# A change to a kernel

A Trainium2 kernel in Tile. Each change is traced through the code before it is run; then its result is given, and at the end why.

## The inputs

From the reference program:

~~~python
D_MODEL = 1024
BATCH = 1
SEQ = 1024
DEPTH = 2
DEC_BATCH = 1
DEC_SEQ = 64
PAST_LEN = 256
CHUNK = 64
N_MIXERS = 2
N_POOL = (DEPTH + 1) // 2
N_HGRN = DEPTH // 2
POOL_WINDOWS = (2, 4, 8, 16)
POOL_GROUPS = len(POOL_WINDOWS)
POOL_GW = D_MODEL // POOL_GROUPS
POOL_CACHE = min(max(POOL_WINDOWS) - 1, PAST_LEN)
HG_HEAD_DIM = 128
HG_HEADS = D_MODEL // HG_HEAD_DIM
D_FF = 2816
CONV_W = 3
EPS = 1e-6
kernel_name = 'pool_hgrn2_convffn_stream_step'
F32 = jnp.float32
_drawn_inputs = setup_inputs
def setup_inputs(seed: int = 0) -> dict:
    key = jax.random.key(seed)
    ks = jax.random.split(key, 18)
    n = jax.random.normal
    D, F = D_MODEL, D_FF
    return {
        'x_prompt': n(ks[0], (BATCH, SEQ, D), F32),
        'x_sample': n(ks[1], (DEC_BATCH, DEC_SEQ, D), F32),
        'state_pool': n(ks[2], (N_POOL, DEC_BATCH, POOL_CACHE, D), F32),
        'state_hgrn': 0.5 * n(ks[3], (N_HGRN, DEC_BATCH, HG_HEADS, HG_HEAD_DIM, HG_HEAD_DIM), F32),
        'state_ffn_conv': n(ks[4], (DEPTH, DEC_BATCH, CONV_W - 1, F), F32),
        'norm_mix_g': 1.0 + 0.02 * n(ks[5], (DEPTH, D), F32),
        'pool_w': n(ks[6], (N_POOL, POOL_GROUPS, POOL_GW, POOL_GW), F32) * POOL_GW ** -0.5,
        'pool_scale': 1.0 + 0.1 * n(ks[7], (N_POOL, D), F32),
        'hgrn_w_in': n(ks[8], (N_HGRN, D, 4 * D), F32) * D ** -0.5,
        'hgrn_lb_logits': 0.1 * n(ks[9], (DEPTH, D), F32),
        'hgrn_norm_g': 1.0 + 0.02 * n(ks[10], (N_HGRN, D), F32),
        'hgrn_w_out': n(ks[11], (N_HGRN, D, D), F32) * D ** -0.5,
        'norm_ffn_g': 1.0 + 0.02 * n(ks[12], (DEPTH, D), F32),
        'ffn_w_up': n(ks[13], (DEPTH, D, 2 * F), F32) * D ** -0.5,
        'ffn_conv_w': n(ks[14], (DEPTH, CONV_W, F), F32) * CONV_W ** -0.5,
        'ffn_conv_b': 0.01 * n(ks[15], (DEPTH, F), F32),
        'ffn_w_down': n(ks[16], (DEPTH, F, D), F32) * F ** -0.5,
        'norm_out_g': 1.0 + 0.02 * n(ks[17], (D,), F32),
    }
def setup_inputs(seed=0):
    import zlib
    import numpy as np
    out = dict(_drawn_inputs(seed))
    spreads = {}
    factors = {'hgrn_norm_g': 7.268, 'ffn_conv_b': 8.0, 'norm_out_g': 2.871}
    for name, (base, spread) in spreads.items():
        noise = np.random.default_rng([zlib.crc32(name.encode()), seed]).standard_normal(out[name].shape)
        drawn = base * np.exp(spread * noise) if base else spread * noise
        out[name] = __import__('jax').numpy.asarray(drawn.astype(out[name].dtype))
    for name, factor in factors.items():
        out[name] = (out[name] * factor).astype(out[name].dtype)
    return out
~~~

## The kernel

This version passes the check below. Parts that the changes do not touch are left out, as marked.

~~~python
from contextlib import ExitStack
import numpy as np
import concourse.bass as bass
import concourse.tile as tile
from concourse import mybir
from concourse._compat import with_exitstack
F32 = mybir.dt.float32
F32R = mybir.dt.float32r
I32 = mybir.dt.int32
U8 = mybir.dt.uint8
AF = mybir.ActivationFunctionType
ALU = mybir.AluOpType
AX = mybir.AxisListType
P = 128
D = 1024
ND = 8
NF = 22
H = 8
# ... lines 19 to 31 stand in the diff
NS = 64
CH = [(0, 384, 0), (384, 384, 0), (768, 256, 64)]
# ... lines 34 to 40 stand in the diff
PG_CW = 72
PG_CB = PG_CW + 2 * 3 * NF
PG_HIST = PG_CB + 2 * NF
PG_N = PG_HIST + 2 * 2 * NF
@with_exitstack
def trunk_kernel(ctx: ExitStack, tc: tile.TileContext, xtok, xs_tok, hist_tok, xf, par, gmix, pw, winm, ident_in,
                 masks_in, w_up, w_dn, w_in, w_out, s0, y_out, npool, nhg, nconv):
    nc = tc.nc
    PSUM = bass.MemoryType.PSUM
# ... lines 50 to 58 stand in the diff
    sp = sp_ctx.enter_context(tc.tile_pool(name="sp", bufs=1))
    pA = ctx.enter_context(tc.tile_pool(name="pA", bufs=3, space=PSUM))
    pB = ctx.enter_context(tc.tile_pool(name="pB", bufs=5, space=PSUM))
    def bankA(nm):
        return pA.tile([P, 512], F32, name=nm, tag="A")
    def bankB(nm):
# ... lines 65 to 124 stand in the diff
            self.make, self.prio, self.deps, self.tail = make, prio, list(deps), tail
            self.gen, self.ready, self.done, self.value = None, 0.0, None, None
            tasks.append(self)
        def when(self):
            t = self.ready
            for d, lag in self.deps:
                if d.done is None:
                    return None
                t = max(t, d.done + lag)
            return t
    def fill(t):
        n = int(t / 0.22)
        if n > 0:
            ps = bankB("fill")
# ... lines 139 to 145 stand in the diff
                if w is None:
                    continue
                if w <= now and (best is None or t.prio < best.prio):
                    best = t
                if soon is None or w < soon[0]:
                    soon = (w, t)
            if best is None:
                fill(min(soon[0] - now, now_max - now))
                now, best = soon
# ... lines 155 to 163 left out
    def mmc(n, passes=1):
        return passes * (n / 2.4 + 2.5) / 1e3
# ... lines 166 to 170 left out
    nc.scalar.activation(act0, act0, AF.Exp)
    prm = cons.tile([P, PG_N], F32, name="prm")
    ncv = [cons.tile([P, NF, 4], F32, name=f"ncv{l}") for l in range(2)]
# ... lines 174 to 179 stand in the diff
        return prm[:, base + i:base + i + 1]
    def rstd(ss, nb, nm):
        t = tiny.tile([P, 3, 4], F32, name=f"nt_{nm}", tag="newton")
        m, y, a = (t[:, i, :nb] for i in range(3))
        nc.vector.tensor_scalar(m, ss[0], 1.0 / ss[1], EPS, op0=ALU.mult, op1=ALU.add)
# ... lines 185 to 192 left out
        nc.vector.tensor_tensor(a, a, m, op=ALU.mult)
        nc.vector.scalar_tensor_tensor(y, a, 1.875, y, op0=ALU.add, op1=ALU.mult)
        return y
    def blocks(c):
        n = NCOL[c]
        return [(b * P, min(P, n - b * P)) for b in range((n + P - 1) // P)]
# ... lines 199 to 211 stand in the diff
            with tc.issue_after(last.ins):
                for d in range(ND):
                    nc.scalar.activation(x[c][:, d, :], x[c][:, d, :], AF.Copy, scale=col(gbase, d))
# ... lines 215 to 220 stand in the diff
            nc.tensor.transpose(pt[:w, i * P:(i + 1) * P], acc[:, o:o + w], ident)
        ss = tiny.tile([P, 4], F32, name=f"ss_{nm}", tag="ss")
        full = sum(1 for _, w in blk if w == P)
        if full < len(blk):
            nc.vector.memset(ss[:, :len(blk)], 1.0)
        nc.vector.tensor_reduce(ss[:, :full], pt[:, :full * P].rearrange("p (b f) -> p b f", f=P), axis=AX.X, op=ALU.add)
        for i, (o, w) in enumerate(blk):
            if w < P:
                nc.vector.tensor_reduce(ss[:w, i:i + 1], pt[:w, i * P:(i + 1) * P], axis=AX.X, op=ALU.add)
        r = rstd((ss[:, :len(blk)], D), len(blk), nm)
        yield 0.11 * len(blk), N_RSTD[kind]
# ... lines 232 to 239 stand in the diff
                on_pool = c < 2 or d in (2, 5)
                eng, r_ = (nc.gpsimd, rs) if on_pool else (nc.vector, pr)
                eng.tensor_tensor(x[c][:, d, :], x[c][:, d, :], r_[:, :n], op=ALU.mult)
                if c < 2 and d % 2 or c == 2 and (d % 2 == 0 or d == ND - 1):
# ... lines 244 to 254 stand in the diff
        nc.vector.tensor_tensor(lbt[:, 0], lg[:, 0], lg[:, 1], op=ALU.max)
        nc.vector.tensor_tensor(lbt[:, 1], lg[:, 0], lbt[:, 0], op=ALU.subtract)
        nc.vector.tensor_tensor(lbt[:, 2], lg[:, 1], lbt[:, 0], op=ALU.subtract)
        nc.scalar.activation(lbt[:, 1:3], lbt[:, 1:3], AF.Exp)
        nc.vector.tensor_tensor(lbt[:, 3], lbt[:, 1], lbt[:, 2], op=ALU.add)
        nc.vector.reciprocal(lbt[:, 3], lbt[:, 3])
        nc.vector.tensor_tensor(lbt[:, 1], lbt[:, 1], lbt[:, 3], op=ALU.mult)
        nc.vector.tensor_tensor(lbt[:, 2], lbt[:, 2], lbt[:, 3], op=ALU.mult)
# ... lines 263 to 269 stand in the diff
        toks.append(lst + ([(-1, NS)] if nsmp else []))
    def token_sums(c):
        lst = []
        for i, (t, w) in enumerate(toks[c]):
            if c == 1 and i < 2:
                xt = x[2].rearrange("p d n -> p (d n)")[:, i * D:(i + 1) * D]
            else:
                xt = sp.tile([P, D], F32, name=f"xt{t}", tag="xt", bufs=4)
            if t < 0:
                rows, k, var = NS, NS + 15, 2
                nc.sync.dma_start(xt[:NS], xs_tok)
                ld = nc.sync.dma_start(xt[NS:k], hist_tok)
            else:
                rows, var = (w, 1) if t == 0 else (w + 16, 0)
                k = rows
                ld = nc.sync.dma_start(xt[:rows], xtok[t + w - rows:t + w])
            lst.append((t, w, xt, rows, k, var))
        if c == 0:
# ... lines 288 to 294 stand in the diff
        for i, (t, w, xt, rows, k, var) in enumerate(lst):
            junk = hn_lo[c].rearrange("p d n -> p (d n)")[:, (i % 2) * D:(i % 2 + 1) * D]
            if c == 0 and i % 2:
                nc.vector.tensor_tensor_reduce(junk[:rows], xt[:rows], xt[:rows], 1.0, 0.0, ALU.mult, ALU.add, ss[:rows, i:i + 1])
            else:
                nc.scalar.activation(junk[:rows], xt[:rows], AF.Square, accum_out=ss[:rows, i:i + 1])
        if c == 0:
            nc.sync.dma_start(x[c], xf[c])
        else:
# ... lines 304 to 310 stand in the diff
            with tc.issue_after(ld.ins):
                load_ready()
        return lst, ss
        yield
    def pool_diffs(c, lst, ss):
        n, npmt = NCOL[c], CH[c][1]
        r = rstd((ss[:, :len(lst)], D), len(lst), f"p{c}")
        wr = []
        for i, (t, w, xt, rows, k, var) in enumerate(lst):
            if t < 0:
                continue
            wt = sp.tile([P, 4 * TW], F32, name=f"wr{t}", tag="wr", bufs=4)
            if i % 2:
                nc.scalar.activation(wt[:rows], wm[var][:rows], AF.Copy, scale=r[:rows, i:i + 1])
            else:
# ... lines 326 to 332 stand in the diff
                    nc.vector.scalar_tensor_tensor(xt[:rows], xt[:rows], r[:rows, i:i + 1], gB[:rows], op0=ALU.mult, op1=ALU.mult)
                    nc.scalar.dma_start(npool[1], xt[49:64])
                elif t == SEQ - 64:
                    nc.vector.scalar_tensor_tensor(gB[64:80], xt[64:80], r[64:80, i:i + 1], gB[64:80], op0=ALU.mult, op1=ALU.mult)
                    nc.scalar.dma_start(npool[0], gB[65:80])
        yield 0.0, L_WR[c]
        def diffs(d):
            pd = bankB(f"pd{c}_{d}")
            o = 0
            for i, (t, w, xt, rows, k, var) in enumerate(lst):
                wt = wm[var] if t < 0 else wr[i]
                nc.tensor.matmul(pd[:, o:o + w], xt[:k, d * P:(d + 1) * P], wt[:k, d // 2 * TW:d // 2 * TW + w], start=True, stop=True)
                o += w
            g = col(PG_MIX0, d)
            nc.scalar.activation(hn_hi[c][:, d, :npmt], pd[:, :npmt], AF.Copy, scale=g)
            nc.vector.scalar_tensor_tensor(hn_lo[c][:, d, :npmt], pd[:, :npmt], g, hn_hi[c][:, d, :npmt].bitcast(F32), op0=ALU.mult, op1=ALU.subtract)
            if npmt < n:
                split(hn_hi[c][:, d, npmt:], hn_lo[c][:, d, npmt:], pd[:, npmt:n], nc.vector)
        for d in range(ND):
            diffs(d)
            yield len(lst) * mmc(TW, 4), 0.0
        if c == 2:
            sp_ctx.close()
    def pool_mix(c):
# ... lines 357 to 471 stand in the diff
            nc.scalar.copy(masks[:, :, i * MW:(i + 1) * MW], mraw[:, :3 * MW].rearrange("p (l t) -> p l t", l=3))
        return
        yield
    def buf(nm, tag, bufs=2, w=NMAX):
        return gp.tile([P, w], F32, name=nm, tag=tag, bufs=bufs)
    S = {}
    def proj(h, c, stage, out, ks):
        n = NCOL[c]
# ... lines 480 to 496 stand in the diff
                nc.vector.tensor_tensor(q[:, NMAX:NMAX + n], q[:, NMAX:NMAX + n], ps[:, :n], op=ALU.mult)
                out["q"] = q
            elif k == 1:
                f = buf(f"f{h}_{c}", "f")
                kk = buf(f"k{h}_{c}", "k")
                nc.scalar.activation(f[:, :n], ps[:, :n], AF.Sigmoid)
                nc.scalar.activation(kk[:, :n], ps[:, :n], AF.Sigmoid, scale=-1.0)
                nc.scalar.activation(f[:, :n], f[:, :n], AF.Identity, bias=lbt[:, 4, h:h + 1], scale=lbt[:, 5, h:h + 1])
# ... lines 505 to 511 stand in the diff
                gt = buf(f"gt{h}_{c}", "gt")
                nc.scalar.activation(gt[:, :n], ps[:, :n], AF.Sigmoid)
                nc.vector.tensor_tensor(gt[:, :n], gt[:, :n], ps[:, :n], op=ALU.mult)
                out["gt"] = gt
            yield mmc(n, 3), 0.0
    def core(h, c, pr, stage):
# ... lines 518 to 524 left out
        nm = f"{h}_{c}"
        if smp:
            S[("s", h)] = gp.tile([P, P], F32, name=f"S0_{h}", tag="S0")
            nc.sync.dma_start(S[("s", h)], s0[h])
        def to_tokens(dst, src, nm2):
            pt = bankB(nm2)
            for i, (o, w) in enumerate(blk):
                nc.tensor.transpose(pt[:w, i * P:(i + 1) * P], src[:, o:o + w], ident)
# ... lines 533 to 545 stand in the diff
                lev = len(tl) - 1
                m = (n if lev < 6 else so) >> (lev + 1)
                o = sum(a.shape[-1] for a in tl[1:])
                two = tl[-1][:, :2 * m].rearrange("p (m two) -> p m two", two=2)
                nc.vector.tensor_tensor(tp[:, o:o + m], two[:, :, 0], two[:, :, 1], op=ALU.mult)
                tl.append(tp[:, o:o + m])
# ... lines 552 to 561 left out
        for lev in range(3):
            totals(2 * lev + 1)
            hh = 4 ** lev
# ... lines 565 to 585 left out
            for i, ps in enumerate(pls):
                r, num = blk[2 * i][1], min(2, nb - 2 * i)
                dst = at[:r, 2 * i * P:2 * i * P + num * r].rearrange("p (b m w) -> p b m w", b=num, w=4 * hh)
                src = ps[:r, :num * 3 * r // 2].rearrange("p (b e m w) -> p b e m w", b=num, e=2, w=3 * hh)
# ... lines 590 to 612 left out
        kt = slot(f"kt{nm}", "hr", 2)
# ... lines 614 to 636 left out
        stage[0] = 3
        yield nb * mmc(P, 4), LAT_STATE
# ... lines 639 to 645 stand in the diff
            if old[i] is not None:
                nc.tensor.matmul(po[:w, fs], qq[:, o:o + w], old[i], start=False, stop=True)
        for i, (o, w) in enumerate(blk):
# ... lines 649 to 655 stand in the diff
        stage[0] = 4
        yield nb * mmc(P, 8), LAT_RMS
        while "gt" not in pr:
            yield 0.0, 0.2
        gt = pr["gt"]
# ... lines 661 to 665 left out
        oh = slot(f"ogh{nm}", f"hh{c}", 2, F32R, n)
        ol = slot(f"ogl{nm}", f"hl{c}", 2, F32R, n)
        split(oh, ol, ogr[:, :n], nc.vector)
        stage[0] = 5
        yield nb * 0.109, 0.0
# ... lines 671 to 686 stand in the diff
    cores, outs, tail, stages = [], [], [], []
    for h in range(H):
        for c in range(3):
            main[0] += 1
            deps = [(start, 0.0)]
# ... lines 692 to 700 left out
            first = Task(lambda h=h, c=c, st2=st2, out=out: proj(h, c, st2, out, range(NK)), main[0], deps)
            prev = Task(lambda h=h, c=c, st2=st2, out=out: proj(h, c, st2, out, range(NK, 4)), main[0], [(first, 0.0)])
            cores.append(Task(lambda h=h, c=c, out=out, st=st: core(h, c, out, st), 100 + h * 3 + c, [(first, LAT_START)]))
            if h % 2:
                pair = [cores[-4], cores[-1]]
                deps = [(cores[-1], LAT_OG[h == H - 1])]
                if outs:
                    deps.append((outs[-1], 0.0))
# ... lines 709 to 718 stand in the diff
        for t in range(TW):
            for s in range(t - win + 1, t + 1):
                wm[s + 16, 0, g, t] += np.float32(1.0 / win)
                if s >= 0:
                    wm[s, 1, g, t] += np.float32(1.0 / min(win, t + 1))
# ... lines 724 to 777 left out
        return nc.dram_tensor(name, shape, F32, kind="ExternalOutput").ap()
# ... lines 779 to 794 left out
~~~

## The check

Each version is built for the chip and then run in the instruction-level simulator with its race detector on. The run must end, and the outputs must be finite and agree with the reference within bounds. A version can fail by a data race, a semaphore race, a deadlock, NaN or inf, wrong values, a read of memory that it has not written, or a refusal by the build. The simulator fills memory that was never written with NaN and refuses most reads of bytes that still belong to an earlier tile. Tile gives a tile its slot at its first write; tiles of one tag take their slots in the order in which the code first writes them, while other ready work may be reordered; a deadlock over slots is found when the kernel is built. The race detector takes semaphore waits and drains, with what follows from them, as order. Queue order serves between TensorE's matmuls and transposes, except in the row-tile case below; on another engine it does not order a compute instruction's write after an earlier compute instruction's read, whatever the distance. It also counts as data races, when nothing orders them, two engines on one PSUM bank and 32-partition quadrant, reads included; two matmuls from different row tiles of one tiling mode into one bank and quadrant; and two Pool instructions in which different Q7 cores both read or both write the same 16 partitions, the cores being counted from each operand's start partition. A wait on an engine's compute instruction covers its earlier compute instructions. Most reads of SBUF or PSUM bytes last written under another tensor's name are refused, padding included.

## Change 1, to the kernel above

~~~diff
--- before.py
+++ after.py
@@ -19,13 +19,14 @@
 EPS = 1e-6
 LAT_LEVEL, LAT_COPY, LAT_STATE, LAT_RMS, LAT_START, LAT_DIAG, LAT_LAST = 3.21, 1.44, 1.7, 8.95, 0.77, 1.94, 1.54
 LAT_OG = (5.59, 2.06)
-L_HID, L_PD = 6.36, 0.01
+L_HID, L_PD = 8.5, 0.01
 L_TOK, L_WR = (1.84, 7.56, 15.25), (0.5, 6.74, 6.97)
 T_FILL = 6.3
 N_SUM = (3.73, 5.0, 7.29, 3.53)
 N_RSTD = (5.22, 6.22, 6.06, 6.57)
 N_STEP = (0.6, 1.62, 1.34, 0.0)
 N_END = (-7.13, -6.74, -4.0, 0.0)
+L_MIX = (1.1, 1.1, 2.2, 4.4)
 NK = 3
 MW = 3 * P // 2
 SEQ = 1024
@@ -34,7 +35,9 @@
 NCOL = [a + b for _, a, b in CH]
 NMAX = 384
 TW = 96
-NW = 6
+HW_ = D // 2
+NR, NR_G = 8, 3
+NRAW = 6
 SLOT = NMAX + 4
 WINS = (2, 4, 8, 16)
 PG_MIX0, PG_MIX1, PG_FFN0, PG_FFN1, PG_OUT, PG_PSC, PG_GN, PG_L0, PG_L1 = (8 * i for i in range(9))
@@ -50,9 +53,8 @@
     cons = ctx.enter_context(tc.tile_pool(name="cons", bufs=1))
     xp = ctx.enter_context(tc.tile_pool(name="xp", bufs=1))
     hnp = ctx.enter_context(tc.tile_pool(name="hnp", bufs=1))
-    rawp = ctx.enter_context(tc.tile_pool(name="rawp", bufs=1))
-    wp = ctx.enter_context(tc.tile_pool(name="wp", bufs=NW))
-    tmp = ctx.enter_context(tc.tile_pool(name="tmp", bufs=2))
+    rawp = ctx.enter_context(tc.tile_pool(name="rawp", bufs=NRAW))
+    wp = ctx.enter_context(tc.tile_pool(name="wp", bufs=1))
     wk = ctx.enter_context(tc.tile_pool(name="wk", bufs=1))
     tiny = ctx.enter_context(tc.tile_pool(name="tiny", bufs=2))
     sp_ctx = ExitStack()
@@ -65,60 +67,104 @@
         return pB.tile([P, 512], F32, name=nm, tag="B")
     queue = []
     loaded = {}
-    def q_add(key, src):
-        queue.append((key, src))
-    order, dead = [], set()
+    places = {}
+    free = [(i, False) for i in range(NR)]
     def load_ready(most=None):
-        while queue and (len(order) < NW or order[-NW] in dead) and (most is None or len(order) < most):
-            key, src = queue.pop(0)
-            i = len(order)
-            order.append(key)
-            hi = wp.tile([P, D], F32R, name=f"whi{i}", tag="whi")
-            lo = wp.tile([P, D], F32R, name=f"wlo{i}", tag="wlo")
-            if i in (1, 3, 5):
-                raw = sp.tile([P, D], F32, name=f"raw{i}", tag="raw2")
-            else:
-                raw = rawp.tile([P, D], F32, name=f"raw{i}", tag="raw")
-            nc.sync.dma_start(raw, src)
-            nc.scalar.copy(hi, raw)
-            for o in range(0, D, D // 2):
-                cs = slice(o, o + D // 2)
-                nc.gpsimd.tensor_tensor(lo[:, cs], raw[:, cs], hi[:, cs].bitcast(F32), op=ALU.subtract)
+        while queue and (most is None or len(loaded) < most):
+            ph, key, make = queue[0]
+            own = [p for p in free if p[1]] if ph == "g" else []
+            p = own[0] if own else next((p for p in free if not p[1]), None)
+            if p is None:
+                return
+            free.remove(p)
+            queue.pop(0)
+            places[key] = p
+            i, extra = p
+            pool = gp if extra else wp
+            nm = "_".join(str(k) for k in key)
+            hi = pool.tile([P, HW_], F32R, name=f"whi{nm}", tag=f"whi{i}", bufs=1)
+            lo = pool.tile([P, HW_], F32R, name=f"wlo{nm}", tag=f"wlo{i}", bufs=1)
+            src = make(nm)
+            nc.scalar.copy(hi, src)
+            nc.gpsimd.tensor_tensor(lo, src, hi.bitcast(F32), op=ALU.subtract)
             loaded[key] = (hi, lo)
+    def raw_block(nm, src, i):
+        raw = rawp.tile([P, HW_], F32, name=f"raw{nm}", tag="raw")
+        nc.sync.dma_start(raw, src[:, i * HW_:(i + 1) * HW_])
+        return raw
+    def q_unit(ph, key, src, halves=(0, 1)):
+        for i in halves:
+            queue.append((ph, key + (i,), lambda nm, i=i: raw_block(nm, src, i)))
+    PARTS = {"a11": (0,), "a12": (1,), "a21": (2,), "a22": (3,), "a5": (0, 1, ALU.add), "a2": (2, 3, ALU.add),
+             "a1": (0, 3, ALU.add), "a7": (1, 3, ALU.subtract), "a6": (2, 0, ALU.subtract)}
+    def q_mix(key, gate, val, part):
+        bs = PARTS[part]
+        def make(nm):
+            t = [raw_block(f"{nm}_{b}", (gate, val)[b // 2], b % 2) for b in bs[:2]]
+            if len(t) > 1:
+                nc.vector.tensor_tensor(t[0], t[0], t[1], op=bs[2])
+            return t[0]
+        queue.append(("f", key + (part,), make))
     def drop(*keys):
-        dead.update(keys)
+        for k in keys:
+            p = places.pop(k)
+            if not p[1] or mix["g"]:
+                free.append(p)
         load_ready()
+    def both(*key):
+        return key + (0,), key + (1,)
     def get(key):
         return loaded[key]
+    def unit(key, o):
+        return loaded[key + (o // HW_,)], slice(o % HW_, o % HW_ + P)
     def need(*keys):
         while any(k not in loaded for k in keys):
             yield 0.0, 0.5
-    def mm3(ps, w, wsl, a_hi, a_lo, first, last):
-        nc.tensor.matmul(ps, w[0][:, wsl], a_hi, start=first, stop=False)
-        nc.tensor.matmul(ps, w[0][:, wsl], a_lo, start=False, stop=False)
-        nc.tensor.matmul(ps, w[1][:, wsl], a_hi, start=False, stop=last)
+    def mm3(ps, w, wsl, a_hi, a_lo, first, last, more=False):
+        nc.tensor.matmul(ps, w[0][:, wsl], a_hi, start=first, stop=False, skip_group_check=more)
+        nc.tensor.matmul(ps, w[0][:, wsl], a_lo, start=False, stop=False, skip_group_check=more)
+        nc.tensor.matmul(ps, w[1][:, wsl], a_hi, start=False, stop=last, skip_group_check=more)
     def split(hi, lo, src, lo_eng):
         nc.scalar.copy(hi, src)
         lo_eng.tensor_tensor(lo, src, hi.bitcast(F32), op=ALU.subtract)
-    def ffn_units(l, js):
-        for j in js:
-            q_add(("up", l, j), w_up[l, j])
-            q_add(("up", l, NF + j), w_up[l, NF + j])
-        for j in js:
-            q_add(("dn", l, j), w_dn[l, j])
     groups = [[2 * i, 2 * i + 1] for i in range(11)]
-    q_add(("pw", 0), pw[0])
-    q_add(("pw", 1), pw[1])
-    for g in groups:
-        ffn_units(0, g)
+    PLAIN = ("a11", "a12", "a21", "a22")
+    def ffn_units(l):
+        def mixes(j, parts, x=""):
+            for p in parts:
+                q_mix(("up" + x, l, j), w_up[l, j], w_up[l, NF + j], p)
+        def dn(js):
+            for i in range(2):
+                for j in js:
+                    q_unit("f", ("dn", l, j), w_dn[l, j], (i,))
+        for gi, (j0, j1) in enumerate(groups):
+            if gi == 0:
+                for p in ("a22", "a2", "a11", "a5", "a1"):
+                    mixes(j0, (p,))
+                    mixes(j1, (p,))
+                for j in (j0, j1):
+                    mixes(j, ("a7", "a6"))
+                for j in (j0, j1):
+                    mixes(j, PLAIN, "p")
+                continue
+            mixes(j0, ("a11", "a22", "a1", "a5", "a12", "a21"))
+            dn(groups[gi - 1])
+            mixes(j0, ("a2", "a7", "a6"))
+            if gi < len(groups) - 1:
+                mixes(j1, ("a11", "a22", "a1", "a5", "a12", "a21", "a2", "a7", "a6"))
+            else:
+                mixes(j1, ("a11", "a22", "a1", "a5", "a2", "a7", "a6", "a12", "a21"))
+        dn(groups[-1])
+    q_unit("f", ("pw", 0), pw[0])
+    q_unit("f", ("pw", 1), pw[1])
+    ffn_units(0)
     for h in range(H):
         for k in range(4):
-            q_add(("in", h, k), w_in[k, h])
+            q_unit("g", ("in", h, k), w_in[k, h])
         if h % 2:
-            q_add(("out", h - 1), w_out[h - 1])
-            q_add(("out", h), w_out[h])
-    for g in groups:
-        ffn_units(1, g)
+            q_unit("g", ("out", h - 1), w_out[h - 1])
+            q_unit("g", ("out", h), w_out[h])
+    ffn_units(1)
     tasks = []
     class Task:
         def __init__(self, make, prio, deps=(), tail=0.0):
@@ -139,7 +185,13 @@
             for _ in range(n):
                 nc.tensor.matmul(ps[:, :P], warm, warm, start=True, stop=True)
     def run(now, now_max):
+        cnt=0
         while tasks:
+            cnt+=1
+            if cnt>60000:
+                import inspect
+                msg=[(t.prio,t.done,t.gen and t.gen.gi_frame and (t.gen.gi_code.co_name,t.gen.gi_frame.f_lineno, t.gen.gi_yieldfrom and (t.gen.gi_yieldfrom.gi_code.co_name,t.gen.gi_yieldfrom.gi_frame.f_locals.get('t'),t.gen.gi_yieldfrom.gi_frame.f_lineno, t.gen.gi_yieldfrom.gi_yieldfrom and str(t.gen.gi_yieldfrom.gi_yieldfrom.gi_frame.f_locals)[:200]))) for t in tasks if t.when() is not None]
+                raise RuntimeError(str((now,msg,free,places,[q[1] for q in queue[:3]])))
             best = soon = None
             for t in tasks:
                 w = t.when()
@@ -174,6 +226,29 @@
     x = [xp.tile([P, ND, NCOL[c]], F32, name=f"x{c}") for c in range(3)]
     hn_hi = [hnp.tile([P, ND, NCOL[c]], F32R, name=f"hnhi{c}") for c in range(3)]
     hn_lo = [hnp.tile([P, ND, NCOL[c]], F32R, name=f"hnlo{c}") for c in range(3)]
+    mix = {"g": False}
+    for t, c, o in (("4", 0, 0), ("2", 0, 4), ("3", 1, 0), ("5", 1, 4)):
+        mix[t] = tuple(a[c][:, o:o + 4, :] for a in (hn_hi, hn_lo))
+    mixed = set()
+    phase_ctx = [None]
+    def phase_pool(nm):
+        if phase_ctx[0] is not None:
+            phase_ctx[0].close()
+        phase_ctx[0] = ExitStack()
+        return phase_ctx[0].enter_context(tc.tile_pool(name=nm, bufs=1, reuse_waits="tile"))
+    def open_mix(l):
+        mix["g"] = False
+        free[:] = [p for p in free if not p[1]]
+        pool = phase_pool(f"mix{l}")
+        for t in ("1", "7", "6"):
+            mix[t] = tuple(pool.tile([P, 4, NMAX], F32R, name=f"mix{l}{p}{t}") for p in ("h", "l"))
+    gp = None
+    def open_g():
+        nonlocal gp
+        gp = phase_pool("g")
+        mix["g"] = True
+        free.extend((NR + i, True) for i in range(NR_G))
+        load_ready()
     def slot(nm, tag, bufs=1, dt=F32, w=SLOT):
         return wk.tile([P, w], dt, name=nm, tag=tag, bufs=bufs)
     def col(base, i):
@@ -199,13 +274,13 @@
     def norm(c, gbase, nm, kind):
         final = kind == 3
         n = NCOL[c]
-        acc = [tmp.tile([P, NMAX], F32, name=f"acc{i}_{nm}", tag=f"acc{i}", bufs=1) for i in range(2)]
+        acc = [slot(f"acc{i}_{nm}", "ge", 3) for i in range(2)]
         for d in range(ND):
             a = acc[d % 2][:, :n]
             if d < 2:
                 nc.scalar.activation(a, x[c][:, d, :], AF.Square)
             else:
-                sq = tmp.tile([P, NMAX], F32, name=f"sq_{nm}{d}", tag="sq")
+                sq = slot(f"sq_{nm}{d}", "cv", 3)
                 last = nc.scalar.activation(sq[:, :n], x[c][:, d, :], AF.Square)
                 (nc.vector if kind == 0 or final and c == 2 or d % 2 else nc.gpsimd).tensor_tensor(a, a, sq[:, :n], op=ALU.add)
         if final:
@@ -215,6 +290,7 @@
         yield 0.0, N_SUM[kind]
         a0, acc = acc
         nc.vector.tensor_tensor(acc[:, :n], acc[:, :n], a0[:, :n], op=ALU.add)
+        acc = acc[:, :n]
         pt = bankB(f"nps_{nm}")
         blk = blocks(c)
         for i, (o, w) in enumerate(blk):
@@ -232,8 +308,11 @@
         pr = bankB(f"nr_{nm}")
         for i, (o, w) in enumerate(blk):
             nc.tensor.transpose(pr[:, o:o + w], r[:w, i:i + 1].to_broadcast([w, P]), ident[:w, :w])
+        if kind in (0, 2) and c < 2:
+            yield from mixes(c, gbase, nm, pr[:, :n], kind // 2)
+            return
         if final:
-            rs = tmp.tile([P, NMAX], F32, name=f"r_{nm}", tag="t", bufs=3)
+            rs = slot(f"r_{nm}", "cv", 3)
             nc.scalar.copy(rs[:, :n], pr[:, :n])
         for d in range(ND):
             if final:
@@ -244,11 +323,43 @@
                     d0 = d - (0 < d and (c < 2 or d % 2 == 0))
                     nc.sync.dma_start(y_out[c][:, d0:d + 1, :], x[c][:, d0:d + 1, :])
             else:
-                t = tmp.tile([P, NMAX], F32, name=f"hn_{nm}{d}", tag="t", bufs=3)
+                t = slot(f"hn_{nm}{d}", "cv", 3)
                 nc.vector.scalar_tensor_tensor(t[:, :n], x[c][:, d, :], col(gbase, d), pr[:, :n], op0=ALU.mult, op1=ALU.mult)
                 split(hn_hi[c][:, d, :], hn_lo[c][:, d, :], t[:, :n], (nc.vector, nc.gpsimd)[d % 2 or kind == 2])
                 if d < ND - 1:
                     yield 0.0, N_STEP[kind]
+    rows = {}
+    def mix_row(nm, i, d, gbase, r, tag="cv", bufs=3):
+        t = slot(nm, tag, bufs)[:, :NMAX] if tag == "cv" else slot(nm, tag, bufs, F32, NMAX)
+        nc.vector.scalar_tensor_tensor(t, x[i][:, d, :], col(gbase, d), r, op0=ALU.mult, op1=ALU.mult)
+        return t
+    def mixes(c, gbase, nm, pr, l):
+        rows["pr", c] = pr
+        for k in range(4):
+            keep = mix_row(f"keep{nm}_{k}", c, k + 4 * c, gbase, pr, (f"hh{c}", f"hl{c}")[k // 2], 2)
+            rows[c, k] = keep
+            oth = mix_row(f"oth{nm}_{k}", c, k + 4 - 4 * c, gbase, pr)
+            single, pair = ("2", "4") if c == 0 else ("5", "3")
+            split(mix[single][0][:, k, :], mix[single][1][:, k, :], keep, (nc.vector, nc.gpsimd)[k % 2])
+            nc.vector.tensor_tensor(oth, oth, keep, op=ALU.subtract)
+            split(mix[pair][0][:, k, :], mix[pair][1][:, k, :], oth, (nc.gpsimd, nc.vector)[k % 2])
+            yield 0.0, L_MIX[c]
+    def late(gbase, l):
+        open_mix(l)
+        for t in ("1", "7", "6"):
+            for k in range(4):
+                nm = f"late{l}{t}{k}"
+                if t == "1":
+                    m, oth = slot(nm, "cv", 3)[:, :NMAX], rows[0, k]
+                elif t == "7":
+                    m = oth = mix_row(nm, 0, k + 4, gbase, rows["pr", 0])
+                else:
+                    m = oth = mix_row(nm, 1, k, gbase, rows["pr", 1])
+                nc.vector.tensor_tensor(m, oth, rows[t != "6", k], op=ALU.add)
+                split(mix[t][0][:, k, :], mix[t][1][:, k, :], m, nc.gpsimd)
+            mixed.add((l, t))
+            if t != "6":
+                yield 0.0, L_MIX[2 + (t == "1")]
     lbt = cons.tile([P, 6, ND], F32, name="lbt")
     def lower_bound():
         lg = prm[:, PG_L0:PG_L0 + 16].rearrange("p (a b) -> p a b", a=2)
@@ -263,7 +374,7 @@
         nc.vector.tensor_tensor(lbt[:, 4], lbt[:, 1], lbt[:, 2], op=ALU.add)
         nc.vector.tensor_tensor(lbt[:, 4], lbt[:, 4], lbt[:, 1], op=ALU.subtract)
         nc.vector.tensor_scalar(lbt[:, 5], lbt[:, 4], -1.0, 1.0, op0=ALU.mult, op1=ALU.add)
-    wm = [slot(f"wm{i}", ("hh1", "hh1", "hl1")[i], 2, F32, 4 * TW) for i in range(3)]
+    wm = [sp.tile([P, 4 * TW], F32, name=f"wm{i}") for i in range(3)]
     toks = []
     for c, (t0, npmt, nsmp) in enumerate(CH):
         lst = [(t, min(TW, t0 + npmt - t)) for t in range(t0, t0 + npmt, TW)]
@@ -288,7 +399,7 @@
             for i in (1, 0):
                 nc.sync.dma_start(wm[i], winm[i])
             nc.sync.dma_start(ident, ident_in)
-            load_ready(1)
+            load_ready(2)
             nc.sync.dma_start(prm, par)
         ss = tiny.tile([P, 4], F32, name=f"pss{c}", tag="ss")
         nc.vector.memset(ss[:, :4], 1.0)
@@ -304,7 +415,7 @@
             with tc.issue_after(ld.ins):
                 nc.sync.dma_start(x[c], xf[c])
         if c == 0:
-            load_ready(3)
+            load_ready(6)
         if c == 1:
             lower_bound()
             nc.sync.dma_start(wm[2], winm[2])
@@ -326,7 +437,7 @@
                 nc.vector.tensor_scalar(wt[:rows], wm[var][:rows], r[:rows, i:i + 1], None, op0=ALU.mult)
             wr.append(wt)
         if c == 2:
-            gB = sp.tile([P, D], F32, name="gB", tag="raw2")
+            gB = sp.tile([P, D], F32, name="gB")
             nc.sync.dma_start(gB, gmix.to_broadcast([P, D]))
             for i, (t, w, xt, rows, k, var) in enumerate(lst):
                 if t < 0:
@@ -357,115 +468,197 @@
         n = NCOL[c]
         for e in range(ND):
             g = e // 2
-            w2 = get(("pw", g // 2))
             pe = bankB(f"pe{c}{e}")
             for kt in range(2):
                 o = (g % 2) * 512 + kt * 256 + (e % 2) * P
-                mm3(pe[:, :n], w2, slice(o, o + P), hn_hi[c][:, 2 * g + kt, :], hn_lo[c][:, 2 * g + kt, :], kt == 0, kt == 1)
+                mm3(pe[:, :n], *unit(("pw", g // 2), o), hn_hi[c][:, 2 * g + kt, :], hn_lo[c][:, 2 * g + kt, :], kt == 0, kt == 1)
             nc.vector.scalar_tensor_tensor(x[c][:, e, :], pe[:, :n], col(PG_PSC, e), x[c][:, e, :], op0=ALU.mult, op1=ALU.add)
             yield mmc(n, 6), 0.0
         if c == 2:
-            drop(("pw", 0), ("pw", 1))
+            drop(*both("pw", 0), *both("pw", 1))
     hn_ready = []
     for c in range(3):
         ts = Task(lambda c=c: token_sums(c), 10 + c, [(tk, 0.0)] if c else [])
-        tk = Task(lambda c=c, ts=ts: pool_diffs(c, *ts.value), 7 + c, [(ts, L_TOK[c])])
+        tk = Task(lambda c=c, ts=ts: pool_diffs(c, *ts.value), 7 + c, [(ts, L_TOK[c])] + ([(pm, 0.0)] if c == 2 else []))
         pm = Task(lambda c=c: pool_mix(c), 4 + c, [(tk, L_PD)])
         hn_ready.append(Task(lambda c=c: norm(c, PG_FFN0, f"f0{c}", 0), c, [(pm, 0.0)], N_END[0]))
+    late_deps = [(tk, 0.0)]
     main = [1000]
-    def ffn(l, hn_ready, also, gbase, nm, kind):
+    def ffn(l, hn_ready, late_deps, gin, gbase, nm, kind):
         carry = cons.tile([P, NF, 2], F32, name=f"carry{l}", tag="carry")
-        def up(j, jj, c, hid):
+        N0, N2 = NCOL[0], NCOL[2]
+        def conv(j, c, ge):
             n = NCOL[c]
             npmt, nsmp = CH[c][1:]
-            yield from need(("up", l, j), ("up", l, NF + j))
-            wg, wv = get(("up", l, j)), get(("up", l, NF + j))
-            pg = bankA(f"pg{l}_{j}_{c}")
-            pv = bankA(f"pv{l}_{j}_{c}")
-            for ps, w in ((pg, wg), (pv, wv)):
-                for kt in range(ND):
-                    mm3(ps[:, :n], w, slice(kt * P, kt * P + P), hn_hi[c][:, kt, :], hn_lo[c][:, kt, :], kt == 0, kt == ND - 1)
-                    if kt < ND - 1 or ps is pg:
-                        yield mmc(n, 3), 0.0
-            ge = slot(f"ge{l}_{j}_{c}", "ge", 2)
-            if c == 0:
-                nc.gpsimd.memset(ge[:, 0:2], 0.0)
-            else:
-                nc.gpsimd.tensor_copy(ge[:, 0:2], carry[:, j, :])
-            nc.scalar.copy(ge[:, 2:2 + npmt], pg[:, :npmt])
-            if not nsmp:
-                nc.gpsimd.tensor_copy(carry[:, j, :], ge[:, npmt:npmt + 2])
             wd = n
             if nsmp:
                 hb = PG_HIST + (l * NF + j) * 2
                 nc.gpsimd.tensor_copy(ge[:, npmt + 2:npmt + 4], prm[:, hb:hb + 2])
-                nc.scalar.copy(ge[:, npmt + 4:npmt + 4 + nsmp], pg[:, npmt:n])
                 wd = n + 2
                 nc.gpsimd.tensor_copy(ncv[l][:, j, 0:2], ge[:, npmt:npmt + 2])
                 nc.gpsimd.tensor_copy(ncv[l][:, j, 2:4], ge[:, npmt + 2 + nsmp:npmt + 4 + nsmp])
             cw = [PG_CW + (l * 3 + i) * NF + j for i in range(3)]
             cb = PG_CB + l * NF + j
-            t = slot(f"cv{l}_{j}_{c}", "cv", 2)
+            t = slot(f"cv{l}_{j}_{c}", "cv", 3)
             nc.scalar.activation(t[:, :wd], ge[:, 2:2 + wd], AF.Identity, bias=prm[:, cb:cb + 1], scale=prm[:, cw[2]:cw[2] + 1])
             nc.vector.scalar_tensor_tensor(t[:, :wd], ge[:, 0:wd], prm[:, cw[0]:cw[0] + 1], t[:, :wd], op0=ALU.mult, op1=ALU.add)
             nc.vector.scalar_tensor_tensor(t[:, :wd], ge[:, 1:1 + wd], prm[:, cw[1]:cw[1] + 1], t[:, :wd], op0=ALU.mult, op1=ALU.add)
             nc.scalar.activation(t[:, :wd], t[:, :wd], AF.Silu)
+            return t
+        def hidden(j, jj, c, t, val, hid):
+            n = NCOL[c]
+            npmt, nsmp = CH[c][1:]
             hr = slot(f"hr{l}_{j}_{c}", "hr", 2)
-            nc.vector.tensor_tensor(hr[:, :npmt], t[:, :npmt], pv[:, :npmt], op=ALU.mult)
+            nc.vector.tensor_tensor(hr[:, :npmt], t[:, :npmt], val[:, :npmt], op=ALU.mult)
             if nsmp:
-                nc.vector.tensor_tensor(hr[:, npmt:n], t[:, npmt + 2:n + 2], pv[:, npmt:n], op=ALU.mult)
-            hid[jj] = (slot(f"hh{l}_{j}_{c}", f"hh{c}", 2, F32R, n), slot(f"hl{l}_{j}_{c}", f"hl{c}", 2, F32R, n))
-            split(hid[jj][0], hid[jj][1], hr[:, :n], nc.vector)
-            if nsmp:
-                drop(("up", l, j), ("up", l, NF + j))
-            yield mmc(n, 3), 0.0
-        def down(js, c, hid):
-            n = NCOL[c]
-            yield from need(*[("dn", l, j) for j in js])
+                nc.vector.tensor_tensor(hr[:, npmt:n], t[:, npmt + 2:n + 2], val[:, npmt:n], op=ALU.mult)
+            hid[c][jj] = (slot(f"hh{l}_{j}_{c}", f"hh{c}", 2, F32R, n), slot(f"hl{l}_{j}_{c}", f"hl{c}", 2, F32R, n))
+            split(hid[c][jj][0], hid[c][jj][1], hr[:, :n], nc.vector)
+        def prod(ps, key, t, first=True):
+            yield from need(key)
+            while t in "176" and (l, t) not in mixed:
+                yield 0.0, 0.5
+            for k in range(4):
+                mm3(ps[:, :N0], get(key), slice(k * P, k * P + P), mix[t][0][:, k, :], mix[t][1][:, k, :], first and k == 0, k == 3, not first)
+                if k < 3:
+                    yield mmc(N0, 3), 0.0
+        def kept(nm, tag, bufs, ps):
+            m = slot(nm, tag, bufs)[:, :N0]
+            nc.scalar.copy(m, ps[:, :N0])
+            return m
+        def plain(key, j, jj, hid):
+            pg, pv = bankA(f"pg{l}_{j}"), bankA(f"pv{l}_{j}")
+            for ps, parts in ((pg, PLAIN[:2]), (pv, PLAIN[2:])):
+                for kt in range(ND):
+                    w = key + (parts[kt // 4],)
+                    yield from need(w)
+                    mm3(ps[:, :N2], get(w), slice(kt % 4 * P, kt % 4 * P + P), hn_hi[2][:, kt, :], hn_lo[2][:, kt, :], kt == 0, kt == ND - 1)
+                    if kt % 4 == 3:
+                        drop(w)
+                    if kt < ND - 1:
+                        yield mmc(N2, 3), 0.0
+                if ps is pg:
+                    npmt = CH[2][1]
+                    ge = slot(f"ge{l}_{j}_2", "ge", 3)
+                    nc.gpsimd.tensor_copy(ge[:, 0:2], carry[:, j, :])
+                    nc.scalar.copy(ge[:, 2:2 + npmt], pg[:, :npmt])
+                    nc.scalar.copy(ge[:, npmt + 4:N2 + 4], pg[:, npmt:N2])
+                    cv = conv(j, 2, ge)
+                    yield mmc(N2, 3), 0.0
+            hidden(j, jj, 2, cv, pv, hid)
+            yield mmc(N2, 3), 0.0
+        class Block:
+            def __init__(self, j, jj, hid):
+                self.j, self.jj, self.hid, self.key = j, jj, hid, ("up", l, j)
+            def part(self, t, keep=False):
+                j, jj, hid, key, nm = self.j, self.jj, self.hid, self.key, f"{l}_{self.j}"
+                w = key + ({"3": "a11", "4": "a22"}.get(t, "a" + t),)
+                if t in "345" or t == "2":
+                    bank = "x" if t in "35" else "y"
+                    chained = t in "52"
+                    if not chained:
+                        setattr(self, bank, bankA(f"p{bank}{nm}"))
+                    ps = getattr(self, bank)
+                else:
+                    ps, chained = bankB(f"pz{t}{nm}"), False
+                yield from prod(ps, w, t, not chained)
+                if not keep:
+                    drop(w)
+                if t in "341":
+                    if hasattr(self, "e"):
+                        nc.vector.tensor_tensor(self.e, self.e, ps[:, :N0], op=ALU.add)
+                    else:
+                        self.e = kept(f"e{nm}", "e", 2, ps)
+                elif t == "5":
+                    self.ge1 = slot(f"ge{nm}_1", "ge", 3)
+                    nc.scalar.copy(self.ge1[:, 2:2 + N0], ps[:, :N0])
+                    nc.gpsimd.tensor_copy(carry[:, j, :], self.ge1[:, N0:N0 + 2])
+                elif t == "2":
+                    self.v0 = kept(f"v{nm}", "v", 2, ps)
+                elif t == "7":
+                    g0 = slot(f"g{nm}", "g", 1)[:, :N0]
+                    nc.gpsimd.tensor_tensor(g0, self.e, self.ge1[:, 2:2 + N0], op=ALU.subtract)
+                    ge0 = slot(f"ge{nm}_0", "ge", 3)
+                    nc.gpsimd.memset(ge0[:, 0:2], 0.0)
+                    nc.gpsimd.tensor_tensor(self.e, self.e, self.v0, op=ALU.subtract)
+                    nc.vector.tensor_tensor(ge0[:, 2:2 + N0], g0, ps[:, :N0], op=ALU.add)
+                    nc.gpsimd.tensor_copy(self.ge1[:, 0:2], ge0[:, N0:N0 + 2])
+                    hidden(j, jj, 0, conv(j, 0, ge0), self.v0, hid)
+                else:
+                    nc.vector.tensor_tensor(self.e, self.e, ps[:, :N0], op=ALU.add)
+                    hidden(j, jj, 1, conv(j, 1, self.ge1), self.e, hid)
+                yield mmc(N0, 3), 0.0
+        def parts(*steps):
+            for b, t in steps:
+                yield from b.part(t)
+        def up_a(b):
+            yield from b.part("3", True)
+            yield from b.part("4", True)
+            yield from parts((b, "1"), (b, "5"))
+            yield from plain(b.key, b.j, b.jj, b.hid)
+        def up_b(b, end):
+            if end:
+                yield from b.part("3", True)
+                yield from b.part("4", True)
+                yield from parts(*((b, t) for t in "15276"))
+                yield from plain(b.key, b.j, b.jj, b.hid)
+            else:
+                yield from parts(*((b, t) for t in "276"))
+        def down(js, cs, hid):
+            yield from need(*(k for j in js for k in both("dn", l, j)))
             for d in range(ND):
-                pd = bankB(f"dn{l}_{js[0]}_{c}_{d}")
-                for jj, j in enumerate(js):
-                    mm3(pd[:, :n], get(("dn", l, j)), slice(d * P, d * P + P), hid[jj][0], hid[jj][1], jj == 0, jj == len(js) - 1)
-                nc.vector.tensor_tensor(x[c][:, d, :], x[c][:, d, :], pd[:, :n], op=ALU.add)
-                yield mmc(n, 3 * len(js)), 0.0
-            if c == 2:
-                drop(*[("dn", l, j) for j in js])
+                for c in cs:
+                    n = NCOL[c]
+                    pd = bankB(f"dn{l}_{js[0]}_{c}_{d}")
+                    for jj, j in enumerate(js):
+                        mm3(pd[:, :n], *unit(("dn", l, j), d * P), hid[c][jj][0], hid[c][jj][1], jj == 0, jj == len(js) - 1)
+                    nc.vector.tensor_tensor(x[c][:, d, :], x[c][:, d, :], pd[:, :n], op=ALU.add)
+                    if c == 2 and d % 4 == 3:
+                        drop(*(("dn", l, j, d // 4) for j in js))
+                    yield mmc(n, 3 * len(js)), 0.0
         def finish():
             nc.sync.dma_start(nconv[l], ncv[l])
             return
             yield
-        after, dn_prev, up_prev = [], [None] * 3, None
+        prev, before = None, None
+        def task(make, deps):
+            main[0] += 1
+            return Task(make, main[0], deps)
         for gi, js in enumerate(groups):
             hid = [{}, {}, {}]
-            last = gi == len(groups) - 1
-            order = [(j, c) for c in range(3) for j in js] if last or gi == 0 else [(j, c) for j in js for c in range(3)]
-            ups = [[], [], []]
-            for j, c in order:
-                deps = [(hn_ready[c], 0.0)] + (also if c else []) if gi == 0 else []
-                if dn_prev[c]:
-                    deps.append((dn_prev[c], 0.0))
-                if up_prev:
-                    deps.append((up_prev, 0.0))
-                main[0] += 1
-                up_prev = Task(lambda j=j, c=c, hid=hid, js=js: up(j, js.index(j), c, hid[c]), main[0], deps)
-                ups[c].append(up_prev)
-            for c in range(3):
-                deps = [(t, L_HID) for t in ups[c]]
-                if c:
-                    deps.append((dn_prev[c - 1], 0.0))
-                elif gi:
-                    deps.append((dn_prev[2], 0.0))
-                dn_prev[c] = Task(lambda c=c, hid=hid, js=js: down(js, c, hid[c]), 500, deps)
-                if last:
-                    after.append(Task(lambda c=c: norm(c, gbase, f"{nm}{c}", kind), c, [(dn_prev[c], 0.0)], N_END[kind]))
-        Task(lambda: finish(), 400, [(t, 0.0) for t in dn_prev])
+            b0, b1 = (Block(j, jj, hid) for jj, j in enumerate(js))
+            if gi == 0:
+                both_ = lambda ts, bs=(b0, b1): parts(*((b, t) for t in ts for b in bs))
+                mixer = Task(lambda: late(gin, l), 3, [(hn_ready[1], 0.0)] + late_deps)
+                t0 = task(lambda: both_("42"), [(hn_ready[0], 0.0)])
+                t1 = task(lambda: both_("35"), [(t0, 0.0), (hn_ready[1], 0.0)])
+                t2 = task(lambda b0=b0, b1=b1: parts((b0, "1"), (b1, "1"), (b0, "7"), (b0, "6"), (b1, "7"), (b1, "6")), [(t1, 0.0), (hn_ready[1], -N_END[kind - 1])])
+                prev = t2
+                for b in (b0, b1):
+                    prev = task(lambda b=b: plain(("upp", l, b.j), b.j, b.jj, b.hid), [(prev, 0.0), (hn_ready[2], 0.0)])
+            else:
+                a = task(lambda b=b0: up_a(b), [(prev, 0.0)])
+                Task(lambda f=before: down(*f), 500, [(prev, L_HID), (a, 0.0)])
+                prev = task(lambda b=b0: up_b(b, False), [(a, 0.0)])
+                end = gi == len(groups) - 1
+                if not end:
+                    prev = task(lambda b=b1: up_a(b), [(prev, 0.0)])
+                prev = task(lambda b=b1, end=end: up_b(b, end), [(prev, 0.0)])
+            before = js, (0, 1, 2), hid
+        after, dn = [], None
+        for c in range(3):
+            deps = [(dn, 0.0)] if dn else []
+            deps.append((prev, L_HID if c == 2 else 0.0))
+            dn = Task(lambda c=c, js=js, hid=hid: down(js, (c,), hid), 500, deps)
+            after.append(Task(lambda c=c: norm(c, gbase, f"{nm}{c}", kind), c, [(dn, 0.0)], N_END[kind]))
+        Task(finish, 400, [(dn, 0.0)])
         return after
-    hn_ready = ffn(0, hn_ready, [(tk, 0.0)], PG_MIX1, "m1", 1)
-    masks = cons.tile([P, 3, 2 * MW], U8, name="masks")
-    gp = None
+    hn_ready = ffn(0, hn_ready, late_deps, PG_FFN0, PG_MIX1, "m1", 1)
+    masks = None
     def hgrn_start():
-        nonlocal gp
-        gp = ctx.enter_context(tc.tile_pool(name="gp", bufs=1, reuse_waits="tile"))
+        nonlocal masks
+        open_g()
+        masks = gp.tile([P, 3, 2 * MW], U8, name="masks")
         mraw = buf("mraw", "q", w=2 * NMAX)
         nc.sync.dma_start(mraw[:, :3 * MW], masks_in)
         for i in range(2):
@@ -480,17 +673,16 @@
         if c == 0 and 0 in ks:
             S[h] = None
         for k in ks:
-            yield from need(("in", h, k))
+            yield from need(*both("in", h, k))
             ps = bankA(f"pj{h}_{c}_{k}")
-            w = get(("in", h, k))
             for kt in range(ND):
-                mm3(ps[:, :n], w, slice(kt * P, kt * P + P), hn_hi[c][:, kt, :], hn_lo[c][:, kt, :], kt == 0, kt == ND - 1)
+                mm3(ps[:, :n], *unit(("in", h, k), kt * P), hn_hi[c][:, kt, :], hn_lo[c][:, kt, :], kt == 0, kt == ND - 1)
                 if kt < ND - 1:
                     yield mmc(n, 3), 0.0
             while stage and stage[0] < (4, 3, 2, 5)[k]:
                 yield 0.0, 0.2
             if c == 2:
-                drop(("in", h, k))
+                drop(*both("in", h, k))
             if k == 0:
                 q = buf(f"q{h}_{c}", "q", w=2 * NMAX)
                 nc.scalar.activation(q[:, NMAX:NMAX + n], ps[:, :n], AF.Sigmoid)
@@ -505,7 +697,7 @@
                 nc.scalar.activation(kk[:, :n], kk[:, :n], AF.Copy, scale=lbt[:, 5, h:h + 1])
                 out.update(k=kk, f=f)
             elif k == 2:
-                v = slot(f"v{h}_{c}", "cv", 2)
+                v = slot(f"v{h}_{c}", "cv", 3)
                 nc.scalar.copy(v[:, :n], ps[:, :n])
                 out["v"] = v
             else:
@@ -533,13 +725,13 @@
             nc.scalar.copy(dst[:, :full * P], pt[:, :full * P])
             if smp:
                 nc.scalar.copy(dst[:NS, so:so + P], pt[:NS, so:so + P])
-        at = buf(f"at{nm}", "at")
+        at = slot(f"at{nm}", "e", 2)[:, :NMAX]
         def prod(a, b, nm2):
             ps = bankB(nm2)
             for o, w in blk:
                 nc.tensor.matmul(ps[:w, o:o + w], a[:, o:o + w], b[:, o:o + w], start=True, stop=True)
             return ps
-        tp = buf(f"tp{nm}", "tp")
+        tp = slot(f"tp{nm}", "v", 2)
         tl = [f[:, :n]]
         def totals(last):
             while len(tl) <= last:
@@ -639,7 +831,7 @@
         po = bankB(f"po{nm}")
         ss = tiny.tile([P, 4], F32, name=f"gss{nm}", tag="gss")
         nc.gpsimd.memset(ss[:, :4], 1.0)
-        junk = tmp.tile([P, NMAX], F32, name=f"gj{nm}", tag="sq")[:, :P]
+        junk = slot(f"gj{nm}", "g", 1)[:, :P]
         for i, (o, w) in enumerate(blk):
             fs = slice(i * P, (i + 1) * P)
             nc.tensor.matmul(po[:w, fs], at[:w, o:o + w], vt[:w, fs], start=True, stop=old[i] is None)
@@ -649,7 +841,7 @@
             fs = slice(i * P, (i + 1) * P)
             nc.scalar.activation(junk[:w], po[:w, fs], AF.Square, accum_out=ss[:w, i:i + 1])
         r = rstd((ss[:, :nb], P), nb, f"g{nm}")
-        os_ = slot(f"os{nm}", "ge", 2)
+        os_ = slot(f"os{nm}", "ge", 3)
         for i, (o, w) in enumerate(blk):
             fs = slice(i * P, (i + 1) * P)
             nc.scalar.activation(os_[:w, fs], po[:w, fs], AF.Copy, scale=r[:w, i:i + 1])
@@ -671,16 +863,15 @@
         return oh, ol
     def outp(h, c, ogs):
         n = NCOL[c]
-        yield from need(("out", h), ("out", h + 1))
-        w = [get(("out", h)), get(("out", h + 1))]
+        yield from need(*both("out", h), *both("out", h + 1))
         for d in range(ND):
             ps = bankB(f"op{h}_{c}_{d}")
             for i in range(2):
-                mm3(ps[:, :n], w[i], slice(d * P, d * P + P), ogs[i][0], ogs[i][1], i == 0, i == 1)
+                mm3(ps[:, :n], *unit(("out", h + i), d * P), ogs[i][0], ogs[i][1], i == 0, i == 1)
             nc.vector.tensor_tensor(x[c][:, d, :], x[c][:, d, :], ps[:, :n], op=ALU.add)
             yield mmc(n, 6), 0.0
         if c == 2:
-            drop(("out", h), ("out", h + 1))
+            drop(*both("out", h), *both("out", h + 1))
     main[0] += 1
     start = Task(hgrn_start, 0, [(hn_ready[0], -N_END[1])])
     prev = None
@@ -709,10 +900,11 @@
                 outs.append(Task(lambda h=h, c=c, pair=pair: outp(h - 1, c, [t.value for t in pair]), 300 + h * 3 + c, deps))
             if h == H - 1:
                 tail.append(Task(lambda c=c: norm(c, PG_FFN1, f"f1{c}", 2), c, [(outs[-1], 0.0)], N_END[2]))
-    ffn(1, tail, [], PG_OUT, "o", 3)
+    ffn(1, tail, [(outs[-1], 0.0)], PG_FFN1, PG_OUT, "o", 3)
     with tc.manual_schedule(engines={mybir.EngineType.PE}):
         fill(T_FILL)
         run(T_FILL + 4.0, 130.0)
+        phase_ctx[0].close()
 def _window_matrices():
     wm = np.zeros((P, 3, 4, TW), np.float32)
     for g, win in enumerate(WINS):
~~~

### Trace

1. Hunks in order.
- Constants: L_HID, L_MIX, `NR, NR_G = 8, 3`, `NRAW = 6`.
- Pools: `tmp` removed; `rawp` has 6 buffers; `wp` has bufs=1 with per-slot tags.
- Weight queue: half-blocks [P,512], per-slot tags `whi{i}`/`wlo{i}`, mixed blocks from `q_mix`.
- `run` gets a trip counter. `mix` views and phase pools are new.
- `norm` moves to tags ge and cv; `mixes` and `late` are new.
- `wm` goes into `sp`, gB gets its own tag, and tk of chunk 2 waits on pm.
- The FFN becomes `Block` products over banks A/B and tags e, v, g.
- `masks` moves into the phase pool; at, tp and gj move to wk tags.
- proj and outp use `unit`; the last phase pool closes at the end.

2. Is the algebra right? Call a11, a12 the gate halves and a21, a22 the value halves; B11 and B21 are the halves of chunk 0, B12 and B22 those of chunk 1. In `mixes`, c=0 takes keep row k, so mix "2" = B11 and mix "4" = B21-B11. c=1 takes keep row k+4, so mix "5" = B22 and mix "3" = B12-B22. `late` gives "1" = B11+B22. "7" uses `rows[True, k]`, which is key (1,k), giving B21+B22; "6" uses (0,k), giving B12+B11. PARTS gives a1=a11+a22, a7=a12-a22, a6=a21-a11. Then x=M3+M5 is the chunk 1 gate and y=M4+M2 the chunk 0 value. e=M1+M3+M4, and e-x+M7 is the chunk 0 gate; e-y+M6 is the chunk 1 value. All four agree with the plain product.

3. Chained banks. "3" opens with `first and k == 0` True and stops at k=3; ACT or DVE reads the bank, then "5" goes on with start=False. Are the bits still set? By the Trainium skill's PSUM page, bits stay until a start matmul in that bank and quadrant, and engine reads do not alter them. x and y are live tiles with their own banks, so no other start clears them. Tile orders the reads against the later writes.

4. Bank A has 3 buffers. In `up_a`, x and y take two; `plain` gives pg the third and pv the bank x left after "5". y waits for "2" in `up_b`. At the next block x is new and pg, pv are free. In group 0, y0 and y1, then x0 takes the third and x1 takes y0's, which was evacuated in "2". No cycle.

5. Conv edges. ge1[2:386] is chunk 1's gate and carry = ge1[384:386]. ge0[:, 0:2] is zero, and `ge1[:, 0:2]` comes from ge0[384:386], the last two columns of chunk 0, before `conv(j, 1, self.ge1)`. Chunk 2: carry to 0:2, prompt to 2:258, history to 258:260, sample to 260:324, with N2+4 = 324. Every byte that conv reads (0:324) is written.

6. Weight slots, 8 places. Start: pw takes 4, a22 of both 2; `load_ready(6)` stops there. "4" needs only a22, and its first drop loads a2. "4","2" drop four, so a11, a5 of both load; pool_mix c=2 drops four more. "3","5" drop four, so a7/a6 of j1 and plain blocks follow. Middle group b0: a11,a22,a1,a5,a12,a21,dn,dn = 8. Dropping a1 and a5 loads the other two dn halves. Plain drops four, bringing a2,a7,a6 and the next a11. For b1: four dn plus a11,a22,a1,a5 = 8; drops of a1 and a5 bring a12,a21. Last b1: the drops of 1,5 give a2,a7, then 2,7,6 give a6,a12,a21, as `up_b(b, True)` wants. Keys for group 0 plain are "upp" on both sides.

7. HGRN phase, 11 places. Four out halves plus eight in halves make 12. Could this lock? outp depends on cores of the earlier pair, whose projections already had their weights, and `need` yields. So out halves are dropped without the next head's fourth projection. When `open_mix(1)` runs, late waits on outs[-1], whose c=2 drop has used the last extras; "f" entries never take extras. Closing gp is safe there.

8. hh/hl tags. keep rows 0,1 of c=0 fill hh0, 2,3 fill hl0, and last use is in late "6". The hidden of b0's "7" needs hh0, possibly emitted before late "6". It holds an hr slot but frees cv after the product, so late's cv rows go through and DVE work may be reordered. PE's next product needing (l,"6") is emitted only after `mixed` holds it. It clears.

9. Does `late` read stale x? It reads x[0][:,4:] and x[1][:,:4] with pr banks. x changes first in group 0's down, which needs group 1's `a`, after t2 and both plains. pr0 and pr1 hold two of five B banks; late starts on the norm of chunk 1 and pool_diffs of chunk 2, neither using the mixed products. Three banks remain. acc tiles in ge hold two of three slots until the transposes, N_SUM = 3.73 later; one more block's ge fits, and its successor holds only its A bank.

10. hh2 and hr: group 1's plain hidden waits for group 0's down. Down has prio 500, deps prev+8.5 and `a`; its four dn halves are already in `loaded`. It is issued straight after `a`, before up_b. No PE instruction ahead of it needs hh2.

11. Space. x and hn 104448, hh/hl 17408, wp 16×2048 = 32768, rawp 12288, wk 13 slots × 1568 = 20384: 187296. The mix pool is 6×4×384×4 = 36864, giving 224160. Constants: prm 1344, ncv 704, ident 512, carry about 192, lbt 192, warm perhaps 512, small ones, tiny about 256: near 3.8 KB. Total about 228000, against 229376 (224 KiB). The 16 KiB scratch of the SBUF page would refuse this. The old code resolves that: 195264 + sp 26624 = 221888 plus about 4.9 KB of constants also exceeds 212992 and passes. New is old + 36864 - 26624 - 7968 - 1152 (masks) = +1120 bytes. It fits; some constants stand in omitted lines. The g phase: +12288 +1152 -6144 in gp against -9120 in the base, smaller than before.

12. g0 and e-v0 on gpsimd read SBUF only. ge0, e and hidden each have at most one PSUM input. `split` in late uses SBUF sources. F32R tiles are written by ACT copy and subtract. All Pool operands start at partition 0. wm is read only in pool_diffs, before `sp_ctx.close()`. Untagged tiles by name share nothing, as x and ncv show.

13. mix over sp and g over mix: each phase pool opens with `reuse_waits="tile"`, after the last emitted user (tk for sp, the norm behind `prev` for mix0). Final `phase_ctx[0].close()` follows run.

14. Weighing. No certain fault was found. The tightest points are the space total and slot order around group 0. The riskiest new access is the hh0/hh1 and hl0/hl1 keep rows read by `late`; the gate `(l, t) not in mixed` and the mixer's dependence on `hn_ready[1]` close it. The trip counter only raises past 60000. The forecast is a pass, with a build refusal over space or a slot deadlock as the main alternatives.

Verdict before the run: it passes the check (chance of passing: 70 in 100).

### Result

The version passed the check.

## Why change 1 passed

A near version read memory that it had not written, or went out of bounds:

~~~text
RuntimeError: Attempt to read data for sbuf tensor carry0_107 (id: 25) accessed memory that's uninitialized
~~~

From that version to this one:

~~~diff
--- before.py
+++ after.py
@@ -148,9 +148,9 @@
                     mixes(j, PLAIN, "p")
                 continue
-            mixes(j0, PLAIN + ("a1",))
+            mixes(j0, ("a11", "a22", "a1", "a5", "a12", "a21"))
             dn(groups[gi - 1])
-            mixes(j0, ("a5", "a2", "a7", "a6"))
+            mixes(j0, ("a2", "a7", "a6"))
             if gi < len(groups) - 1:
-                mixes(j1, PLAIN + ("a1", "a5", "a2", "a7", "a6"))
+                mixes(j1, ("a11", "a22", "a1", "a5", "a12", "a21", "a2", "a7", "a6"))
             else:
                 mixes(j1, ("a11", "a22", "a1", "a5", "a2", "a7", "a6", "a12", "a21"))
@@ -527,5 +527,5 @@
             nc.scalar.copy(m, ps[:, :N0])
             return m
-        def plain(key, j, jj, hid, rest=()):
+        def plain(key, j, jj, hid):
             pg, pv = bankA(f"pg{l}_{j}"), bankA(f"pv{l}_{j}")
             for ps, parts in ((pg, PLAIN[:2]), (pv, PLAIN[2:])):
@@ -534,5 +534,5 @@
                     yield from need(w)
                     mm3(ps[:, :N2], get(w), slice(kt % 4 * P, kt % 4 * P + P), hn_hi[2][:, kt, :], hn_lo[2][:, kt, :], kt == 0, kt == ND - 1)
-                    if kt % 4 == 3 and parts[kt // 4] not in rest:
+                    if kt % 4 == 3:
                         drop(w)
                     if kt < ND - 1:
@@ -560,6 +560,4 @@
                         setattr(self, bank, bankA(f"p{bank}{nm}"))
                     ps = getattr(self, bank)
-                elif t == "1":
-                    ps, chained = bankA(f"pw{nm}"), False
                 else:
                     ps, chained = bankB(f"pz{t}{nm}"), False
@@ -595,6 +593,8 @@
                 yield from b.part(t)
         def up_a(b):
-            yield from plain(b.key, b.j, b.jj, b.hid, ("a11", "a22"))
-            yield from parts(*((b, t) for t in "341"))
+            yield from b.part("3", True)
+            yield from b.part("4", True)
+            yield from parts((b, "1"), (b, "5"))
+            yield from plain(b.key, b.j, b.jj, b.hid)
         def up_b(b, end):
             if end:
@@ -604,5 +604,5 @@
                 yield from plain(b.key, b.j, b.jj, b.hid)
             else:
-                yield from parts(*((b, t) for t in "5276"))
+                yield from parts(*((b, t) for t in "276"))
         def down(js, cs, hid):
             yield from need(*(k for j in js for k in both("dn", l, j)))
~~~

The easiest place to break is `carry`. Part "5" alone writes it for a block, with `nc.gpsimd.tensor_copy(carry[:, j, :], self.ge1[:, N0:N0 + 2])`, and `plain` reads it with `nc.gpsimd.tensor_copy(ge[:, 0:2], carry[:, j, :])`. Tile orders accesses as the code traces them, so the writer must be traced first. In `up_a`, `yield from parts((b, "1"), (b, "5"))` stands before `plain`. Group 0 runs "35" in t1 before its plain tasks, and the last block runs `"15276"` before `plain`.

In the near version `up_a` opened with `plain` and left "5" to `up_b`'s `"5276"`. From group 1 on, for every block but the last, the block's `carry` columns were therefore read before their own write: "sbuf tensor carry0_107 ... accessed memory that's uninitialized". The name fits `carry{l}` with l = 0. The rule, that unwritten bytes may as a rule not be read, comes from the check and the message; the order comes from the code.

The weight order moved too. In the near version's list for `j0`, a5 stood tenth, behind the four half-blocks of `dn`. With eight places and only a1's given back before "5", the new `up_a` would never have had a5 loaded, so the lists now put a1 and a5 before a12 and a21.

On a chip. No chip run of this version is shown, and a pass in the simulator leaves that open.

The trace in hindsight. Step 5 decides, but only in part: it follows ge1, ge0 and `carry`, yet never asks whether "5" precedes `plain` in `up_a`. Step 4 implies that order with "pv the bank x left after "5"".

Step 6 is false: "For b1: four dn plus a11,a22,a1,a5 = 8". Down runs before `up_b` of b0, so b1 starts with a11,a22,a1,a5,a12,a21,a2,a7 and no dn. Likewise "the drops of 1,5 give a2,a7": the last b1 starts with all but a21, which the drop of "1" loads. The start is wrong as well: "its first drop loads a2" overlooks the `load_ready()` without a limit in `token_sums` for chunk 1, which fills the two free places with a2 of both blocks before "4" runs. None of these changes the outcome.

The pass settles the doubts over space and slot deadlock. Step 11's constants rest partly on left-out lines.

To carry over. When a fused computation is split into parts that are reordered per block, list for every carried tile which part writes it and which reads it, and check in each task sequence (first, middle, last group) that the writer is traced first.
